# A change to a kernel

A Trainium2 kernel in Tile. Each change is traced through the code before it is run; then its result is given, and at the end why.

## The reference

~~~python
import math
import jax, jax.numpy as jnp
from jax import lax
import numpy as np
D_MODEL = 1024
BATCH = 1
SEQ = 256
DEPTH = 2
N_A = DEPTH // 2
N_B = DEPTH - N_A
N_DENSE = (DEPTH + 1) // 2
N_MOE = DEPTH // 2
CONV_WIDTH = 3
HEAD_DIM = 64
N_HEADS = D_MODEL // (2 * HEAD_DIM)
V_DIM = 2 * HEAD_DIM
D_FF = 256 * ((8 * D_MODEL // 3 + 255) // 256)
N_EXPERTS = 8
TOP_K = 2
D_FF_EXPERT = 7 * D_MODEL // 2
Q_BLOCK = 128
EPS = 1e-6
kernel_name = "yoco_shortconv_diffattn_moe"
def rmsnorm(x, g):
    xf = x.astype(jnp.float32)
    y = xf * lax.rsqrt(jnp.mean(xf * xf, axis=-1, keepdims=True) + EPS)
    return (y * g.astype(jnp.float32)).astype(x.dtype)
def lambda_init(layer_idx_1based):
    return 0.8 - 0.6 * math.exp(-0.3 * (layer_idx_1based - 1))
def swiglu(h, w_gu, w_down):
    gu = h @ w_gu
    g, u = jnp.split(gu, 2, axis=-1)
    return (jax.nn.silu(g) * u) @ w_down
def short_conv_mixer(h, w_in, conv_w, w_out):
    S = h.shape[1]
    bcv = h @ w_in
    b, c, v = jnp.split(bcv, 3, axis=-1)
    u = c * v
    up = jnp.pad(u, ((0, 0), (CONV_WIDTH - 1, 0), (0, 0)))
    z = up[:, 0:S] * conv_w[0]
    for j in range(1, CONV_WIDTH):
        z = z + up[:, j:j + S] * conv_w[j]
    return (b * z) @ w_out
def shared_kv(stream, ln_kv, w_kv, k_norm):
    Bsz, S, _ = stream.shape
    h = rmsnorm(stream, ln_kv)
    kv = h @ w_kv
    k = kv[..., :2 * N_HEADS * HEAD_DIM].reshape(Bsz, S, N_HEADS, 2, HEAD_DIM)
    k = rmsnorm(k, k_norm)
    v = kv[..., 2 * N_HEADS * HEAD_DIM:].reshape(Bsz, S, N_HEADS, V_DIM)
    return k, v
def diff_attention(h, k, v, w_q, q_norm, lam_params, sub_norm, w_o, lam_init):
    Bsz, S, _ = h.shape
    scale = HEAD_DIM ** -0.5
    q = (h @ w_q).reshape(Bsz, S, N_HEADS, 2, HEAD_DIM)
    q = rmsnorm(q, q_norm) * scale
    lp = lam_params.astype(jnp.float32)
    lam = (jnp.exp(jnp.sum(lp[0] * lp[1])) - jnp.exp(jnp.sum(lp[2] * lp[3])) + lam_init)
    n_blk = S // Q_BLOCK
    qb = q.reshape(Bsz, n_blk, Q_BLOCK, N_HEADS, 2, HEAD_DIM).transpose(1, 0, 2, 3, 4, 5)
    kpos = jnp.arange(S)
    def block(args):
        qi, bi = args
        s = jnp.einsum('bqhcd,bkhcd->bhcqk', qi, k).astype(jnp.float32)
        qpos = bi * Q_BLOCK + jnp.arange(Q_BLOCK)
        mask = kpos[None, :] <= qpos[:, None]
        s = jnp.where(mask, s, -jnp.inf)
        p = jax.nn.softmax(s, axis=-1)
        a = p[:, :, 0] - lam * p[:, :, 1]
        return jnp.einsum('bhqk,bkhe->bqhe', a.astype(v.dtype), v)
    o = lax.map(block, (qb, jnp.arange(n_blk)))
    o = o.transpose(1, 0, 2, 3, 4).reshape(Bsz, S, N_HEADS, V_DIM)
    o = rmsnorm(o, sub_norm) * (1.0 - lam_init)
    return o.reshape(Bsz, S, N_HEADS * V_DIM) @ w_o
def moe_swiglu(h, w_router, w_gu_e, w_down_e):
    logits = (h @ w_router).astype(jnp.float32)
    top_v, top_i = lax.top_k(logits, TOP_K)
    gates = jax.nn.softmax(top_v, axis=-1)
    combine = jnp.sum(jax.nn.one_hot(top_i, N_EXPERTS, dtype=jnp.float32) * gates[..., None], axis=-2)
    combine = combine.astype(h.dtype)
    out = jnp.zeros_like(h)
    for e in range(N_EXPERTS):
        out = out + combine[..., e:e + 1] * swiglu(h, w_gu_e[e], w_down_e[e])
    return out
def setup_inputs(seed: int = 0) -> dict:
    key = jax.random.key(seed)
    ks = jax.random.split(key, 24)
    D = D_MODEL
    f32 = jnp.float32
    def nrm(k, shape, scale):
        return jax.random.normal(k, shape, f32) * scale
    def gain(k, shape):
        return 1.0 + 0.02 * jax.random.normal(k, shape, f32)
    kv_width = 2 * N_HEADS * HEAD_DIM + N_HEADS * V_DIM
    return {
        "x": jax.random.normal(ks[0], (BATCH, SEQ, D), f32),
        "ln_mix": gain(ks[1], (DEPTH, D)),
        "ln_ffn": gain(ks[2], (DEPTH, D)),
        "conv_w_in": nrm(ks[3], (N_A, D, 3 * D), D ** -0.5),
        "conv_w": nrm(ks[4], (N_A, CONV_WIDTH, D), CONV_WIDTH ** -0.5),
        "conv_w_out": nrm(ks[5], (N_A, D, D), D ** -0.5),
        "ln_kv": gain(ks[6], (D,)),
        "w_kv": nrm(ks[7], (D, kv_width), D ** -0.5),
        "k_norm": gain(ks[8], (HEAD_DIM,)),
        "attn_w_q": nrm(ks[9], (N_B, D, 2 * N_HEADS * HEAD_DIM), D ** -0.5),
        "q_norm": gain(ks[10], (N_B, HEAD_DIM)),
        "lam_params": nrm(ks[11], (N_B, 4, HEAD_DIM), 0.1),
        "sub_norm": gain(ks[12], (N_B, V_DIM)),
        "attn_w_o": nrm(ks[13], (N_B, N_HEADS * V_DIM, D), (N_HEADS * V_DIM) ** -0.5),
        "ffn_w_gu": nrm(ks[14], (N_DENSE, D, 2 * D_FF), D ** -0.5),
        "ffn_w_down": nrm(ks[15], (N_DENSE, D_FF, D), D_FF ** -0.5),
        "router_w": nrm(ks[16], (N_MOE, D, N_EXPERTS), D ** -0.5),
        "moe_w_gu": nrm(ks[17], (N_MOE, N_EXPERTS, D, 2 * D_FF_EXPERT), D ** -0.5),
        "moe_w_down": nrm(ks[18], (N_MOE, N_EXPERTS, D_FF_EXPERT, D), D_FF_EXPERT ** -0.5),
    }
def reference(x, ln_mix, ln_ffn, conv_w_in, conv_w, conv_w_out, ln_kv, w_kv, k_norm,
              attn_w_q, q_norm, lam_params, sub_norm, attn_w_o, ffn_w_gu, ffn_w_down,
              router_w, moe_w_gu, moe_w_down):
    k_sh = None
    v_sh = None
    for i in range(DEPTH):
        h = rmsnorm(x, ln_mix[i])
        if i < N_A:
            x = x + short_conv_mixer(h, conv_w_in[i], conv_w[i], conv_w_out[i])
        else:
            j = i - N_A
            x = x + diff_attention(h, k_sh, v_sh, attn_w_q[j], q_norm[j], lam_params[j],
                                   sub_norm[j], attn_w_o[j], lambda_init(i + 1))
        h = rmsnorm(x, ln_ffn[i])
        if i % 2 == 0:
            x = x + swiglu(h, ffn_w_gu[i // 2], ffn_w_down[i // 2])
        else:
            x = x + moe_swiglu(h, router_w[i // 2], moe_w_gu[i // 2], moe_w_down[i // 2])
        if i == N_A - 1:
            k_sh, v_sh = shared_kv(x, ln_kv, w_kv, k_norm)
    return x
_drawn_inputs = setup_inputs
def setup_inputs(seed=0):
    import zlib
    import numpy as np
    out = dict(_drawn_inputs(seed))
    spreads = {}
    factors = {'ln_kv': 2.851, 'k_norm': 4.676, 'q_norm': 2.86, 'sub_norm': 3.72}
    for name, (base, spread) in spreads.items():
        noise = np.random.default_rng([zlib.crc32(name.encode()), seed]).standard_normal(out[name].shape)
        drawn = base * np.exp(spread * noise) if base else spread * noise
        out[name] = __import__('jax').numpy.asarray(drawn.astype(out[name].dtype))
    for name, factor in factors.items():
        out[name] = (out[name] * factor).astype(out[name].dtype)
    return out
~~~

## The kernel

This version passes the check below. Parts that the changes do not touch are left out, as marked.

~~~python
import math
from contextlib import ExitStack
from functools import partial
import concourse.bass as bass
import concourse.tile as tile
from concourse import mybir
from concourse._compat import with_exitstack
from concourse.masks import make_identity
F32 = mybir.dt.float32
F32R = mybir.dt.float32r
I32 = mybir.dt.int32
AF = mybir.ActivationFunctionType
ALU = mybir.AluOpType
AX = mybir.AxisListType
PSUM = bass.MemoryType.PSUM
P = 128
EPS = 1e-6
# ... lines 18 to 24 stand in the diff
SLOTS = GROUP * GROUPS
TURNS = [0, 5, 1, 2, 6, 3, 4, 7]
# ... lines 27 to 38 stand in the diff
    128.08, 128.09, 128.14, 128.15, 128.22, 128.24, 128.26, 128.28, 128.23, 128.25, 128.27, 128.29, 121.01, 128.16,
    128.21, 128.07, 128.2]
@with_exitstack
def trunk(ctx: ExitStack, tc: tile.TileContext, x, ln_mix, ln_ffn, conv_w_in, conv_w, conv_w_out,
          ln_kv, w_kv, k_norm, attn_w_q, q_norm, lam_params, sub_norm, attn_w_o, ffn_w_gu,
          ffn_w_down, router_w, moe_w_gu, moe_w_down, out):
    nc = tc.nc
    D = x.shape[2]
    KD = D // P
    NT = x.shape[1] // P
    NE = moe_w_gu.shape[1]
    FE = moe_w_down.shape[2]
    F = ffn_w_down.shape[1]
    PE, ACT, DVE = mybir.EngineType.PE, mybir.EngineType.Activation, mybir.EngineType.DVE
    LAM_INIT = 0.8 - 0.6 * math.exp(-0.3)
    assert NT == 2 and KD == 8
    const = ctx.enter_context(tc.tile_pool(name="const", bufs=1))
    small = ctx.enter_context(tc.tile_pool(name="small", bufs=4))
    psum = ctx.enter_context(tc.tile_pool(name="psum", bufs=4, space=PSUM))
    split = ctx.enter_context(tc.tile_pool(name="split", bufs=SPLIT))
    rawp = ctx.enter_context(tc.tile_pool(name="raw", bufs=RAW))
    hTp = ctx.enter_context(tc.tile_pool(name="hT", bufs=3))
    pairs = ctx.enter_context(tc.tile_pool(name="pairs", bufs=PAIRS))
    rooms = ctx.enter_context(tc.tile_pool(name="rooms", bufs=ROOMS))
    n_ = [0]
    def nm(s):
        n_[0] += 1
        return f"{s}_{n_[0]}"
    def room(*dims, dt=F32, pool=rooms):
        t = pool.tile([P, 2048], F32, tag="raw", name=nm("room"))
        t = t.bitcast(dt) if dt is not F32 else t
        names = "abc"[:len(dims)]
        spec = f"p ({' '.join(names)}) -> p {' '.join(names)}"
        return t[:, :math.prod(dims)].rearrange(spec, **dict(zip(names, dims)))
    def bank(tag="B"):
        return psum.tile([P, 512], F32, tag=tag, name=nm("ps" + tag))
    def bank3(tag="B"):
        return bank(tag).rearrange("p (a b) -> p a b", b=P)
    def col_src(w, c0, n):
        return w.rearrange("(k p) n -> p k n", p=P)[:, :, c0:c0 + n]
    def row_src(w, r0, n):
        return w[r0:r0 + n].rearrange("(k p) n -> p k n", p=P)
    def load(src, pieces=1, pool=None):
        if not isinstance(src, tuple):
            m = src.shape[1] // 2
            src = (src[:, :m], src[:, m:])
        got = []
        for part in src:
            a, b = part.shape[1:]
            v = room(a, b, pool=pool() if pool else rawp)
            s = a // pieces
            for i in range(pieces):
                nc.sync.dma_start(v[:, i * s:(i + 1) * s], part[:, i * s:(i + 1) * s])
            got += [v[:, i] for i in range(a)]
        return got
# ... lines 94 to 100 left out
    def quarter(v, g, place):
# ... lines 102 to 105 left out
        def to_hi(j=None):
            if j is None and g is None:
                nc.scalar.activation(hi[:, :n * b], whole, AF.Copy)
            else:
                for j in range(n) if j is None else [j]:
                    nc.scalar.activation(got[j][0], v[j], AF.Copy, scale=1.0 if g is None else g[:, j:j + 1])
# ... lines 112 to 122 left out
    def quarters(v, g=None):
        places.append(places.pop(0))
        per = max(1, 1024 // v[0].shape[1])
        return [quarter(v[i:i + per], None if g is None else g[:, i:i + per], place)
                for i, place in zip(range(0, len(v), per), places[0])]
    def halves(v, g=None, fine=False, pool=()):
        got = []
        for q, hi, lo in quarters(v, g):
# ... lines 131 to 139 left out
    def run_at(at, i):
        for p, f in at:
            if p == i:
                f()
    def cols(ps, xT, w, outer="k", at=()):
# ... lines 145 to 148 left out
        for i, (t, k) in enumerate(order):
            run_at(at, i)
            xh, xl = xT(t)
            mm3(ps[t][:, :w0], xh[:, k], xl[:, k], *w[k], k == 0, k == n - 1)
    def rows(acc, aT, w, first, last, outer="all", f0=0, at=(), cuts=CUTS):
        n = len(w)
        ts_, hs_ = range(len(acc)), range(len(cuts))
# ... lines 156 to 161 left out
        for i, (t, h, k) in enumerate(seq):
            run_at(at, i)
# ... lines 164 to 166 left out
            mm3(acc[t][h][:, :m], aT[t][0][:, f0 + k], aT[t][1][:, f0 + k], wh, wl,
                first and k == 0, last and k == n - 1)
    xs = [const.tile([P, D], F32, tag=f"x{t}", name=f"x{t}") for t in range(NT)]
    def load_x(t):
        nc.sync.dma_start(xs[t], x[0, t * P:(t + 1) * P, :])
    def rows_of(src):
        return src.rearrange("j (k p) -> (j k) p", p=P)
# ... lines 174 to 177 left out
    w_in0 = load(col_src(conv_w_in[0], 0, 512), 2)
    load_x(1)
    w_in1 = load(col_src(conv_w_in[0], D, 512))
# ... lines 181 to 184 left out
    for i, src in ((0, k_norm), (1, q_norm[0])):
        nc.sync.dma_start(vec_rows[6 * KD + i:6 * KD + i + 1].rearrange("o (c d) -> o c d", c=2),
                          bass.AP(tensor=src.tensor, offset=src.offset, ap=[[0, 1], [0, 2], [1, 64]]))
# ... lines 188 to 194 left out
    def turned(rows_, name):
        n = rows_.shape[0]
        got = const.tile([P, n], F32, tag=name, name=name)
        pw = bank()
# ... lines 199 to 201 left out
    pw = bank()
    for _ in range(WARM):
        nc.tensor.transpose(pw[:, :P], ident, ident)
    neg_lam = const.tile([P, 1], F32, tag="nlam", name="neg_lam")
    def late_consts():
        nc.vector.tensor_scalar(g_q, g_q, 64 ** -0.5, None, op0=ALU.mult)
# ... lines 208 to 217 left out
    def rstd_of(ss, n, scale, pre=None):
        r = small.tile([P, 16], F32, tag="rstd", name=nm("rstd"), bufs=6)[:, :n]
        if pre is not None:
            for _ in range(2):
                nc.gpsimd.tensor_tensor(ss, ss, pre, op=ALU.mult)
        nc.gpsimd.tensor_scalar(r, ss, scale, EPS, op0=ALU.mult, op1=ALU.add)
# ... lines 224 to 230 left out
    def evac_by(hi, lo, ps, g):
        nc.scalar.activation(hi, ps, AF.Copy, scale=g)
        nc.vector.scalar_tensor_tensor(lo, ps, g, hi.bitcast(F32), op0=ALU.mult, op1=ALU.subtract)
    def rms(xt):
        ss = small.tile([P, 1], F32, tag="ss", name=nm("ss"))
        nc.scalar.activation(misc[:, 1], xt, AF.Square, accum_out=ss)
        return rstd_of(ss, 1, 1.0 / D)
    def new_T():
        t = room(2, KD, P, dt=F32R, pool=hTp)
        return t[:, 0], t[:, 1]
    def untransposed(t):
        return t.rearrange("p k n -> p (k n)")
    def residual(acc, t, h):
        s = slice(h * 512, h * 512 + 512)
        nc.vector.tensor_add(xs[t][:, s], acc[t][h], xs[t][:, s])
    def accs(n=NT):
        return [[bank("A") for _ in range(2)] for _ in range(n)]
    class Norm:
        def __init__(self):
            self.hT, self.r = {}, {}
        def half(self, t, b, acc=None):
            if acc:
                residual(acc, t, b)
            if b == 0:
                self.hT[t] = new_T()
# ... lines 256 to 262 left out
        def turn(self, t, b, acc=None):
            def run():
                with tc.high_priority():
                    self.half(t, b, acc)
            return run
        def rms(self, t):
            def run():
                self.r[t] = rms(xs[t])
            return run
    w = conv_w_in[0]
    N = Norm()
    mix = turned(mix_rows, "mix")
    N.half(0, 0)
    N.half(0, 1)
    g_mix0, g_mix1 = mix[:, :KD], mix[:, KD:]
# ... lines 278 to 280 left out
    z_ = [room(2, KD, P, dt=F32R) for _ in range(NT)]
    zT = [(z[:, 0], z[:, 1]) for z in z_]
    bc_, uz_ = room(2, NT, 512), room(2, NT, 512)
    def in_tile(c0, at=(), v=None):
        ps = [bank("A") for _ in range(NT)]
        cols(ps, N.of, halves(load(col_src(w, c0, 512)) if v is None else v, g_mix0), "t", at)
        return ps
    def to_T(src, dst):
        pt = bank3()
        for k in range(4):
            nc.tensor.transpose(pt[:, k], src[:, k * P:(k + 1) * P], ident)
# ... lines 292 to 294 left out
    def conv(h, t, u):
        def run():
            to_T(u[t], uT[:, 4 * h:4 * h + 4, t * P:(t + 1) * P])
            z = uz_[:, 1, t].rearrange("p (j n) -> p j n", n=P)
            for j in range(4):
                k = 4 * h + j
                nc.scalar.activation(z[:, j], uT[:, k, t * P:(t + 1) * P], AF.Copy, scale=cw[2][:, k:k + 1])
# ... lines 302 to 308 left out
    def scaled(ps, i):
        got = [bc_[:, i, t] for t in range(NT)]
        for t in range(NT):
            nc.scalar.activation(got[t], ps[t], AF.Copy, scale=N.r[t])
        return got
    at = [(CONV[0], N.turn(1, 0)), (CONV[1], N.turn(1, 1)), (CONV[2], N.rms(0)), (CONV[3], N.rms(1))]
    for h in range(2):
        b = scaled(in_tile(h * 512, at, None if h else w_in0), 0)
        c = scaled(in_tile(D + h * 512, [(5, to_bT(h, 0, b)), (11, to_bT(h, 1, b))],
                           None if h else w_in1), 1)
        if h == 0:
            vec = turned(vec_rows, "vec")
            g_ffn0, g_ffn1, *cw, g_kv = (vec[:, i * KD:(i + 1) * KD] for i in range(6))
            g_k, g_q, g_o = (vec[:, 6 * KD + i:6 * KD + i + 1] for i in range(3))
        pv = in_tile(2 * D + h * 512)
        u = []
        for t in range(NT):
            ut = uz_[:, 0, t]
            nc.vector.scalar_tensor_tensor(ut, pv[t], N.r[t], c[t], op0=ALU.mult, op1=ALU.mult)
            u.append(ut)
        at = [(3, conv(h, 0, u)), (6, conv(h, 1, u))]
    late_consts()
    acc = accs()
    rows(acc, zT, halves(load(row_src(conv_w_out[0], 0, 512))), True, False, "hh", 0,
         at=[(2, conv(1, 0, u)), (4, conv(1, 1, u))])
    N = Norm()
    rows(acc, zT, halves(load(row_src(conv_w_out[0], 512, 512))), False, True, "hh", 4,
         at=[(10, N.turn(0, 0, acc)), (12, N.turn(0, 1, acc))])
# ... lines 337 to 346 left out
    aT_ = [room(2, 2, 512, dt=F32R) for _ in range(2)]
# ... lines 348 to 350 left out
    for gi, (f, n) in enumerate(groups):
        pg = [bank() for _ in range(NT)]
        v = halves(load(col_src(ffn_w_gu[0], f, n)), g_ffn0)
        if gi == 0:
            cols(pg, N.of, v, "t", [(1, N.turn(1, 0, acc)), (3, N.turn(1, 1, acc)), (8, N.rms(0)),
                                    (12, N.rms(1))])
            acc = accs()
        else:
            cols(pg, N.of, v)
        act = []
        for t in range(NT):
            a = act_[:, 2 * (gi % 2) + t]
            nc.scalar.activation(a[:, :n], pg[t][:, :n], AF.Silu, scale=N.r[t])
            act.append(a)
        pu = [bank() for _ in range(NT)]
        cols(pu, N.of, halves(load(col_src(ffn_w_gu[0], F + f, n)), g_ffn0))
        for t in range(NT):
            nc.vector.scalar_tensor_tensor(act[t][:, :n], pu[t][:, :n], N.r[t], act[t][:, :n],
# ... lines 369 to 373 left out
        if pend:
            rows(acc, pend[0], halves(load(row_src(ffn_w_down[0], pend[1], pend[2]))), gi == 1, False,
                 at=[(4, turn_act)])
# ... lines 377 to 380 left out
    rows(acc, pend[0], halves(load(row_src(ffn_w_down[0], pend[1], pend[2]))), False, True, "hh",
         at=[(10, N2.turn(0, 0, acc)), (12, N2.turn(0, 1, acc))])
    N = N2
# ... lines 384 to 386 left out
    heads = [room(2, 4, NT * P, dt=F32R) for _ in range(3)]
    weights = [None, room(4, 2, NT * P)]
    probs = [None, room(2, 8, P, dt=F32R)]
    values = [room(4, 512, dt=F32R, pool=pairs) for _ in range(2)]
# ... lines 391 to 397 left out
    class Normed:
# ... lines 399 to 406 left out
        def scale(self):
            g, w = self.groups, self.width
            self.kn = local.tile([P, 512], F32, tag="act", name=nm("kn"), bufs=3)
            nc.vector.tensor_tensor(self.kn.rearrange("p (g w) -> p g w", w=w),
                                    self.ps.rearrange("p (g w) -> p g w", w=w),
                                    self.r[:, :, None].to_broadcast([P, g, w]), op=ALU.mult)
        def turn(self, g, hi, lo):
            pt = bank3()
            for k in range(4):
                nc.tensor.transpose(pt[:, k], self.kn[:, k * P:(k + 1) * P], ident)
            evac_by(hi, lo, pt, g)
    class Heads:
        def __init__(self, ps, g, room):
            self.ps, self.g, self.n = ps, g, {}
            self.h, self.l = room[:, 0], room[:, 1]
        def norm(self, t):
            def run():
                self.n[t] = Normed(self.ps[t], 8, 64, N.r[t].to_broadcast([P, 8]))
            return run
        def scale(self, t):
            return lambda: self.n[t].scale()
        def turn(self, t):
            s = slice(t * P, (t + 1) * P)
            return lambda: self.n[t].turn(self.g, self.h[:, :, s], self.l[:, :, s])
    def value(ps, t, room):
        return lambda: evac_by(room[:, 2 * t], room[:, 2 * t + 1], ps[t], N.r[t])
    class Softmax:
        def __init__(self, q, k, t):
            self.q, self.k, self.t, self.nk = q, k, t, (t + 1) * P
            self.mx = small.tile([P, 8], F32, tag="mx", name=nm("mx"))
            self.sm = {}
        def scores(self, h0, n):
            q, k, nk = self.q, self.k, self.nk
            qs = slice(self.t * P, (self.t + 1) * P)
            def run():
                ps = [bank(), bank()]
                for h in range(h0, h0 + n):
                    for c in range(2):
                        d = slice(c * 64, c * 64 + 64)
                        mm3(ps[c][:, (h - h0) * nk:(h - h0 + 1) * nk], q.h[d, h, qs], q.l[d, h, qs],
                            k.h[d, h, :nk], k.l[d, h, :nk], True, True)
                for h in range(h0, h0 + n):
                    for c in range(2):
                        s = weights[self.t][:, h, c]
                        nc.vector.tensor_tensor_reduce(
                            out=s, in0=ps[c][:, (h - h0) * nk:(h - h0 + 1) * nk], in1=mask[:, 2 * P - nk:],
                            scale=1.0, scalar=-3.0e38, op0=ALU.add, op1=ALU.max,
                            accum_out=self.mx[:, 2 * h + c:2 * h + c + 1])
                        self.sm[h, c] = s
            return run
        def join(self):
            nmx = small.tile([P, 8], F32, tag="nmx", name=nm("nmx"))
            nc.vector.tensor_scalar(nmx, self.mx, -1.0, None, op0=ALU.mult)
            se = small.tile([P, 8], F32, tag="se", name=nm("se"))
            for h in range(4):
                for c in range(2):
# ... lines 463 to 468 stand in the diff
            nc.vector.reciprocal(c, se[:, 1::2])
            nc.vector.scalar_tensor_tensor(c, c, neg_lam, se[:, 0::2], op0=ALU.mult, op1=ALU.mult)
            self.c = c
        def combine(self):
            c = self.c
            p0, p1 = (weights[self.t][:, :, i] for i in range(2))
            for h in range(4):
                nc.scalar.activation(self.sm[h, 1], self.sm[h, 1], AF.Copy, scale=c[:, h:h + 1])
            nc.gpsimd.tensor_tensor(p0, p0, p1, op=ALU.add)
        def turn(self):
            n = self.t + 1
            self.ph, self.pl = probs[self.t][:, 0], probs[self.t][:, 1]
            for b in range(n):
                pt = bank3()
                for j in range(4):
                    h, kb = divmod(4 * b + j, n)
                    nc.tensor.transpose(pt[:, j], self.sm[h, 0][:, kb * P:(kb + 1) * P], ident)
                evac(self.ph[:, 4 * b:4 * b + 4], self.pl[:, 4 * b:4 * b + 4], pt)
    mixed = {}
    def mix(sm, v, i):
        def run():
            n = sm.t + 1
            po = bank()
            for h in range(4):
                s = slice(h * P, (h + 1) * P)
                for kb in range(n):
                    vh, vl = v[:, 2 * kb], v[:, 2 * kb + 1]
                    mm3(po[:, s], sm.ph[:, h * n + kb], sm.pl[:, h * n + kb], vh[:, s], vl[:, s],
                        kb == 0, kb == n - 1)
            mixed[i, sm.t] = Normed(po, 4, P, sm.r)
        return run
    def out_s(i, t):
# ... lines 501 to 539 stand in the diff
    def new_room():
        if len(ring_) < len(ORDER):
            i = ORDER[len(ring_)]
            ring_.append(last_x if len(ring_) == ORDER.rindex("X") else room(2048, pool={"X": rooms, "Y": pairs, "B": rawp, "S": split, "H": hTp}[i]))
        ring[0] += 1
        return ring_[(ring[0] - 1) % len(ORDER)]
    def by_rows(t):
        return t.rearrange("p (i n) -> p i n", i=2)
    def gate_up_rooms(w, f, n, up):
        src = w.rearrange("(k p) (two n) -> two k p n", p=P, two=2)[up][:, :, f:f + n]
        return [[(slice(0, n), src[k])] for k in range(KD)]
    def down_rooms(w, f, n, apart=False):
        src = w[f:f + n].rearrange("(r p i) n -> r p i n", p=P, i=2)
        if apart:
            return [[(slice(i * D, i * D + D), src[r][:, i]) for i in range(2)] for r in range(n // 256)]
        return [[(None, src[r])] for r in range(n // 256)]
    def load_room(parts):
        r = new_room()
        for c, src in parts:
            nc.sync.dma_start(by_rows(r) if c is None else r[:, c], src)
        return r
    def in_order(experts_, fast=False):
        late_, later_ = [], []
        for j, (gu, down) in enumerate(experts_):
            for f, n in chunks:
                m = len(late_) // 2
                yield from gate_up_rooms(gu, f, n, 0)
                yield from late_[:m]
                yield from gate_up_rooms(gu, f, n, 1)
                yield from late_[m:] or later_
                later_ = []
                late_ = down_rooms(down, f, n, fast and j == NE - 1 and f + n == FE)
                if fast and j + f == 0:
                    yield from late_[:AT_FIRST]
                    later_ = late_[AT_FIRST:]
                    late_ = []
        yield from late_
    numbers = {}
    def weights_of(e):
        if e == 0:
            return moe_w_gu[0, 0], moe_w_down[0, 0]
        return tuple(w[0, bass.ds(numbers[e], 1)].rearrange("o d n -> (o d) n") for w in (moe_w_gu, moe_w_down))
    def all_rooms():
        return in_order((weights_of(e) for e in range(NE)), True)
    srcs = all_rooms()
# ... lines 585 to 590 stand in the diff
    info = [small.tile([P, 2], F32, tag=f"info{t}", name=f"info{t}", bufs=1) for t in range(NT)]
    for t in range(NT):
        nc.gpsimd.iota(info[t][:, :1], pattern=[[1, 1]], base=t * P + 1, channel_multiplier=1,
                       allow_small_or_imprecise_dtypes=True)
    dram = ctx.enter_context(tc.tile_pool(name="dram", bufs=1, space=bass.MemoryType.DRAM))
    before = dram.tile([NT * P, D], F32, name="before")
    ones = local.tile([P, P], F32, tag="ones", name="ones", bufs=1)
    nc.gpsimd.memset(ones, 1.0)
    lower = local.tile([P, NE, NE], F32, tag="lower", name="lower", bufs=1)
    nc.gpsimd.memset(lower, 1.0)
    nc.gpsimd.affine_select(lower, lower, pattern=[[1, NE], [-1, NE]], compare_op=ALU.is_ge, fill=0.0,
                            base=-1, channel_multiplier=0)
    last_x = room(2048)
    hf = [untransposed(i).bitcast(F32) for i in new_T()]
    keep = room(2, 1024).rearrange("p a b -> p (a b)")
    tri = keep[:, 15 * P:]
    nc.gpsimd.affine_select(tri, ones, pattern=[[1, P]], compare_op=ALU.is_ge, fill=0.0, base=-1,
                            channel_multiplier=-1)
    posm = local.tile([P, NT, NE], F32, tag="posm", name="posm", bufs=1)
    gate = local.tile([P, NT, NE], F32, tag="gate", name="gate", bufs=1)
    ranks = {}
    def lights(key, p=slice(0, P)):
        n = p.stop - p.start
        other = key[p, None, :].to_broadcast([n, NE, NE])
        own = key[p, :, None].to_broadcast([n, NE, NE])
        gt = small.tile([P, NE, NE], F32, tag="gt", name=nm("gt"), bufs=2)
        nc.vector.tensor_tensor(gt[p], other, own, op=ALU.is_gt)
        eq = small.tile([P, NE, NE], F32, tag="eq", name=nm("eq"), bufs=2)
        nc.vector.tensor_tensor(eq[p], other, own, op=ALU.is_equal)
        nc.vector.tensor_mul(eq[p], eq[p], lower[p])
        nc.vector.tensor_add(gt[p], gt[p], eq[p])
        ranks[0] = rank = small.tile([P, NE], F32, tag="rank", name=nm("rank"))
# ... lines 623 to 626 left out
    class Route:
# ... lines 628 to 635 left out
        def turn(self, b):
            self.pt = bank3()
            for k in range(4):
                nc.tensor.transpose(self.pt[:, k], xs[self.t][:, (4 * b + k) * P:(4 * b + k + 1) * P], ident)
        def turned(self, b):
            nc.scalar.activation(self.hf[:, 4 * b:4 * b + 4], self.pt, AF.Copy)
        def rms(self):
            for b in range(2):
                nc.scalar.activation(hf[0][:, :512], xs[self.t][:, b * 512:b * 512 + 512], AF.Square,
                                     accum_out=self.ss[:, b:b + 1])
            nc.gpsimd.tensor_tensor(self.ss[:, 0:1], self.ss[:, 0:1], self.ss[:, 1:2], op=ALU.add)
            self.rstd = rstd_of(self.ss[:, 0:1], 1, 1.0 / D)
            nc.gpsimd.tensor_copy(info[self.t][:, 1:], self.rstd)
        def products(self, b):
            if b == 0:
                self.pl = bank()
# ... lines 652 to 668 left out
        def place(self):
            pp = bank()
# ... lines 671 to 707 left out
    class Gather:
# ... lines 709 to 724 left out
        def out(self, b):
            for j in range(self.n):
# ... lines 727 to 729 left out
                else:
                    nc.scalar.activation(dst, self.ps[b][:, j], AF.Copy, scale=g)
        def turn(self, pb, t, groups):
            o = local.tile([P, P], F32, tag="oh", name=nm("oh"))
            nc.vector.tensor_scalar(o, iota[:, :P], self.pos[t], None, op0=ALU.is_equal)
            self.oh[t] = o
            if groups < GROUPS:
                twice_of(o)
                o = twice
            nc.tensor.transpose(pb[:, t * P:(t + 1) * P], o, ident)
# ... lines 740 to 756 left out
    class Fetch:
# ... lines 758 to 786 left out
            nc.gpsimd.indirect_dma_start(out=rows_[:m], out_offset=None, in_=before[:, :],
                                         in_offset=bass.IndirectOffsetOnAxis(ap=number[:m, :1], axis=0))
        def scale(self):
            self.way = local.tile([P, NT * P], F32, tag="back", name=nm("back"))
            nc.vector.tensor_scalar(self.way, iota, self.mine, None, op0=ALU.is_equal)
            m = self.groups * GROUP
            nc.scalar.activation(rows_[:m], rows_[:m], AF.Copy, scale=self.got[:m, 1:2])
        def turn(self, b):
            pt = misc_[b].rearrange("p (k n) -> p k n", n=P)
            for k in range(4):
                nc.tensor.transpose(pt[:, k], rows_[:, (4 * b + k) * P:(4 * b + k + 1) * P], ident)
            for k in range(4):
                dst, g = self.xe[:, 4 * b + k], g_ffn1[:, 4 * b + k:4 * b + k + 1]
                if k % 2:
                    nc.vector.tensor_scalar(dst, pt[:, k, :SLOTS], g, None, op0=ALU.mult)
                else:
                    nc.scalar.activation(dst, pt[:, k, :SLOTS], AF.Copy, scale=g)
        def first_steps(self):
            return [self.one_hot, self.numbers]
        def last_steps(self):
            return [lambda: (self.scale(), self.turn(0)), lambda: self.turn(1)]
    def pos_of(e):
        return [posm[:, t, e:e + 1] for t in range(NT)]
    xe_ = [keep[:, i * KD * SLOTS:(i + 1) * KD * SLOTS].rearrange("p (k s) -> p k s", s=SLOTS) for i in range(2)]
    every = keep[:, 2 * KD * SLOTS:2 * KD * SLOTS + GROUPS * P].rearrange("p (g n) -> p g n", n=P)
    twice = keep[:, 15 * P:]
    acc2 = accs()
    with tc.manual_schedule(engines={PE, ACT, DVE}):
        W0, W1 = way
        g0 = Gather(pos_of(0), [], AT_ONCE)
        for q in w_[0]:
            q[1]()
# ... lines 819 to 826 stand in the diff
            for _ in range(3 if n == 0 else 0):
                nc.tensor.transpose(pw[:, :P], ident, ident)
            for _ in range(n):
                nc.tensor.matmul(pw[:, :256], ident, xs[0][:, :256], start=True, stop=True)
        gu_, misc_ = [], []
        def take_banks():
            gu_.extend(bank("A") for _ in range(GROUPS))
            misc_.append(bank("A"))
            g0.banks += gu_ + misc_
        events += sorted(zip(ROUTE, (
            *(partial(f, b) for w in way for f in (w.residual, w.turn, w.turned, w.products) for b in range(2)),
            *(f for w in way for f in (w.rms, w.choose, w.place, w.placed, w.gates, w.gated)),
            *(partial(g0.one_hot, t) for t in range(NT)),
            *(partial(g0.products, b, t) for t in range(NT) for b in range(0, KD, AT_ONCE)),
            *(partial(g0.out, b) for b in range(0, KD, AT_ONCE)),
            *(partial(warm, n) for n in N_WARM), take_banks, way[-1].fits)),
            key=lambda e: e[0])
        rows(acc2, oT, of_(7), False, True, "kh", 4, at(7))
        fetch(4)
        run_at(at(8), 0)
    misc_.append(bank("B"))
    acc_ = [bank("B") for _ in range(GROUPS)]
    for g, (a, n) in enumerate(((0, P // 2), (0, P // 2), (P // 2, GROUP))):
        nc.gpsimd.tensor_copy(every[:, g].rearrange("p (j s) -> p j s", s=n),
                              ident[:, None, a:a + n].to_broadcast([P, P // n, n]))
    aT_e = [local.tile([P, 512], F32, tag="a" + i, name=nm("a" + i), bufs=1) for i in "hlm"]
    H = P // 2
    y_, rows_ = (untransposed(t).bitcast(F32) for t in new_T())
    nc.gpsimd.memset(y_[SLOTS:], 0.0)
    nc.gpsimd.memset(rows_[SLOTS:], 0.0)
    class Expert:
        def __init__(self, gather, gates, groups):
            self.gather, self.xe, self.gates, self.groups = gather, gather.xe, gates, range(groups)
        def wide(self, n, rooms_of, at=()):
# ... lines 861 to 863 left out
            for k in range(KD):
                r = rooms_of()
                run_at(at, k)
# ... lines 867 to 872 left out
        def gated(self, n):
            h = n // 4
            self.s = []
            for g in self.groups:
                s = local.tile([P, 512], F32, tag="act", name=nm("act"), bufs=3)
                r = self.gather.r
                nc.scalar.activation(s[:, :h], gu_[g][:, :h], AF.Silu, scale=1.0 if r is None else r[:, g:g + 1])
# ... lines 880 to 889 left out
        def turn(self, n):
            h = n // 4
            for g in reversed(self.groups):
                ps = (misc_ + gu_[2:])[g]
                for c in range(h // P):
                    of = slice(c // 2 * 2 * P + c % 2, (c // 2 + 1) * 2 * P, 2) if n == 2048 else slice(c * P, c * P + P)
                    nc.tensor.transpose(ps[:, c * P:(c + 1) * P], self.s[g][:, of], ident)
                if g == 1:
                    nc.vector.tensor_copy(aT_e[g][:, :h], ps[:, :h])
                else:
                    nc.scalar.activation(aT_e[g][:, :h], ps[:, :h], AF.Copy)
# ... lines 901 to 907 left out
        def down_last(self, n, rooms_of):
            m = n // P
            for i in range(m):
                if i % 2 == 0:
                    r = rooms_of()
                for h in range(2):
                    for g in self.groups:
                        j = 2 * h + (i + g) % 2
                        c = i % 2 * D + h * 512
# ... lines 917 to 931 left out
        def down(self, n, part, rooms_of, first=False, last=False):
            for i in part:
                r = rooms_of()
                for g in self.groups:
                    for j in range(4):
                        c = j % 2 * D + j // 2 * 512
                        nc.tensor.matmul(acc_[g][32 * j:32 * j + 32], self.block(n, g, 2 * i + j % 2), r[:, c:c + 512],
                                         start=first and i == 0, stop=last and i == part[-1])
# ... lines 940 to 954 left out
    def store(c=0, n=D):
        for t in range(NT):
            queue = nc.scalar if t and c + n == D else nc.sync
            queue.dma_start(out[0, t * P:(t + 1) * P, c:c + n], xs[t][:, c:c + n])
    def experts(todo, slots, rooms_of, gates, groups_of, late=None):
        seq = [(e, i) for e in todo for i in range(len(chunks))]
        pend, later, ex = None, [], {}
        for e, i in seq:
            n = chunks[i][1]
            at = {0: [], 1: []}
            if i == 0:
                ex[e] = Expert(slots.pop(e), gates(e), groups_of(e))
            else:
                at[0] += later
            if e == 0 and i == 0:
                at[0] += [*(partial(g0.turn, misc_[1], t, groups_of(0)) for t in range(NT)), lambda: g0.back(misc_[1], groups_of(0)),
                          lambda: None, lambda: g0.factors(misc_[0])]
            if 0 <= e < NE - 1:
                if i == 0:
                    nxt = Fetch([by_turn[t][:, 0, e + 1:e + 2] for t in range(NT)], groups_of(e + 1))
                    at[1] += ([lambda: None] * 3 if e == 0 else []) + nxt.first_steps()
                if i == 1:
                    at[1] += nxt.last_steps()
                    slots[e + 1] = nxt
            def behind(half):
                if pend == () and half:
                    x.down(chunks[0][1], range(AT_FIRST, chunks[0][1] // 256), rooms_of)
                if pend:
                    pe, pi = pend
                    m = chunks[pi][1] // 256
                    part = range(half * (m // 2), (half + 1) * (m // 2))
                    ex[pe].down(chunks[pi][1], part, rooms_of, pi == 0, half == 1 and pi == len(chunks) - 1)
            x = ex[e]
            x.wide(n, rooms_of, [(2 + j, f) for j, f in enumerate(at[0])])
# ... lines 989 to 992 left out
            x.wide(n, rooms_of, [(2 + j, f) for j, f in enumerate(at[1])])
            x.act(n)
            behind(1)
            x.turn(n)
# ... lines 997 to 1021 left out
    def late():
# ... lines 1023 to 1027 left out
        key = small.tile([P, NE], F32, tag="key", name="key", bufs=1)
        nc.vector.tensor_copy(key[:, 1:], cnt[:, 1:])
        nc.vector.memset(key[:, :1], 2.0 * NT * P)
        light = lights(key)
# ... lines 1032 to 1053 left out
    fetch(len(ORDER) - len(ahead))
# ... lines 1055 to 1063 left out
    given, there = list(ahead), (ring[0], list(xe_))
    def program(groups):
        ring[0], xe_[:] = there
        ahead, srcs = list(given), all_rooms()
        for _ in given:
# ... lines 1069 to 1074 left out
    def overflow():
        for more in range(0, NT * P - (GROUPS - 1) * GROUP, SLOTS):
            ctr = small.tile([P, 1], F32, tag="ctr", name=nm("ctr"), bufs=1)
            nc.vector.memset(ctr, 1.0)
            with tc.For_i(0, NE, 1) as i:
# ... lines 1080 to 1082 left out
                after = small.tile([P, NT, NE], F32, tag="after", name=nm("after"), bufs=1)
# ... lines 1084 to 1086 left out
                for j, src in enumerate((after, gate)):
                    nc.vector.tensor_tensor(pg_[:, j], src, me[:, None, :].to_broadcast([P, NT, NE]), op=ALU.mult)
# ... lines 1089 to 1091 left out
                todo = list(in_order([(gu, down)]))
# ... lines 1093 to 1107 left out
_INS = ['x', 'ln_mix', 'ln_ffn', 'conv_w_in', 'conv_w', 'conv_w_out', 'ln_kv', 'w_kv', 'k_norm', 'attn_w_q',
        'q_norm', 'lam_params', 'sub_norm', 'attn_w_o', 'ffn_w_gu', 'ffn_w_down', 'router_w', 'moe_w_gu',
# ... lines 1110 to 1131 left out
~~~

## The check

Each version is built for the chip and then run in the instruction-level simulator with its race detector on. The run must end, and the outputs must be finite and agree with the reference within bounds. A version can fail by a data race, a semaphore race, a deadlock, NaN or inf, wrong values, a read of memory that it has not written, or a refusal by the build. The simulator fills memory that was never written with NaN and refuses most reads of bytes that still belong to an earlier tile. Tile gives a tile its slot at its first write; tiles of one tag take their slots in the order in which the code first writes them, while other ready work may be reordered; a deadlock over slots is found when the kernel is built. The race detector takes semaphore waits and drains, with what follows from them, as order. Queue order serves between TensorE's matmuls and transposes, except in the row-tile case below; on another engine it does not order a compute instruction's write after an earlier compute instruction's read, whatever the distance. It also counts as data races, when nothing orders them, two engines on one PSUM bank and 32-partition quadrant, reads included; two matmuls from different row tiles of one tiling mode into one bank and quadrant; and two Pool instructions in which different Q7 cores both read or both write the same 16 partitions, the cores being counted from each operand's start partition. A wait on an engine's compute instruction covers its earlier compute instructions. Most reads of SBUF or PSUM bytes last written under another tensor's name are refused, padding included.

## Change 1, to the kernel above

~~~diff
--- before.py
+++ after.py
@@ -18,7 +18,7 @@
 NEG = -1e30
 CUTS = [(0, 512), (512, 512)]
 SPLIT, RAW, ROOMS, PAIRS = 4, 5, 7, 5
-ORDER = "BBYYYXXXBBXXBYYSSSSXHH"
+ORDER = "YYYBBXXXBBXXBYYSSSSXHH"
 WARM, N_WARM = 14, (0, 1, 1)
 GROUP, GROUPS, AT_ONCE = 32, 3, 2
 AT_FIRST = 6
@@ -27,12 +27,12 @@
 LIGHT = 5
 CONV = [6, 7, 10, 13]
 ATTENTION = [
-    0, 4, 7, 15, 9, 19.01, 21.01, 27.01, 26, 26.01, 27, 32.01, 32, 34, 39, 41, 42, 44, 49, 46, 46.01, 54, 55, 75.03,
-    68, 40, 53.02, 52, 70, 56, 63.01, 56.01, 64, 66.02, 72.01, 71, 75.02, 75.04, 75.05, 75.06, 76, 81.02, 86, 90.01,
-    89, 98, 72, 81.01, 92.01, 100, 76.01, 83, 82.01, 93, 92, 98.01, 96.01, 103, 103.01, 105.01, 105, 118, 10, 10.01,
-    11, 17.01, 17, 19, 20, 21, 27.02, 31, 27.03, 31.02, 31.01, 33, 37, 37.01, 41.01, 41.02, 48, 48.02, 48.01, 48.03,
-    53, 53.01, 61, 63, 63.02, 63.03, 64.01, 66.01, 66, 67, 75, 75.01, 78, 79, 79.01, 81, 82, 83.01, 89.01, 90, 94,
-    94.01, 94.02, 94.03, 95, 96, 105.02, 111, 111.01, 111.03, 111.02, 111.04, 114, 114.01]
+    0, 4, 7, 15, 9, 19.01, 21.01, 27.01, 26, 28, 27, 32.01, 32, 34, 39, 41, 42, 50, 53.5, 65, 46.01, 48.01, 53, 57,
+    66.3, 74, 78.2, 40, 49.5, 52, 70, 56, 63.01, 56.01, 64, 66.02, 72.01, 71, 75.02, 75.04, 76.5, 79, 84, 76.6,
+    81.02, 86, 89.5, 91.5, 89, 98, 72, 81.01, 88.5, 100, 77, 83, 82.01, 93, 92, 98.01, 96.01, 103, 102.5, 105.01,
+    105, 118, 10, 10.01, 11, 17.01, 17, 19, 20, 21, 27.02, 31, 27.03, 31.02, 31.01, 33, 37, 37.01, 41.01, 41.02, 44,
+    44.01, 46, 46.005, 48, 48.005, 58, 58.01, 60, 60.01, 62, 62.01, 64.01, 64.02, 75, 75.01, 76, 76.001, 78, 78.01,
+    80, 80.01, 90, 90.01, 94, 94.01, 94.02, 94.03, 95, 96, 105.02, 111, 111.01, 111.03, 111.02, 111.04, 114, 114.01]
 ROUTE = [
     121, 124, 122, 124.01, 122.01, 125, 124.02, 125.01, 124.03, 128.0, 125.03, 128.05, 127, 128.06, 128.02, 128.1,
     128.11, 125.02, 128.01, 128.03, 128.3, 128.31, 128.12, 128.13, 128.17, 128.18, 128.32, 128.33, 128.04, 128.19,
@@ -463,6 +463,9 @@
                     j = 2 * h + c
                     s = self.sm[h, c]
                     nc.scalar.activation(s, s, AF.Exp, bias=nmx[:, j:j + 1], accum_out=se[:, j:j + 1])
+            self.se = se
+        def joined(self):
+            se = self.se
             self.r = small.tile([P, 4], F32, tag=f"r{self.t}", name=nm("r"), bufs=2)
             nc.vector.reciprocal(self.r, se[:, 0::2])
             c = small.tile([P, 4], F32, tag="c", name=nm("c"))
@@ -501,39 +504,6 @@
         return lambda: mixed[i, t].scale()
     def out_T(i, t):
         return lambda: mixed[i, t].turn(g_o, oT[t][0][:, 4 * i:4 * i + 4], oT[t][1][:, 4 * i:4 * i + 4])
-    wq = attn_w_q[0]
-    src = [(w_kv, 0, g_kv), (wq, 0, g_mix1), (w_kv, 512, g_kv), (wq, 512, g_mix1), (w_kv, D, g_kv),
-           (w_kv, D + 512, g_kv)]
-    ps_ = [[bank("A") for _ in range(NT)] for _ in src]
-    w_ = [quarters(load(col_src(w, c, 512)), g) for w, c, g in src]
-    w_ += [quarters(load(row_src(attn_w_o[0], f, 512))) for f in (0, 512)]
-    k0, q0, k1, q1 = (Heads(ps_[i], g, heads[r]) for i, g, r in ((0, g_k, 0), (1, g_q, 1), (2, g_k, 2), (3, g_q, 0)))
-    s00, s01, s10, s11 = (Softmax(q, k, t) for q, k in ((q0, k0), (q1, k1)) for t in range(NT))
-    v0, v1 = values
-    oT = [new_T() for _ in range(NT)]
-    def part(i, j, f):
-        return lambda: w_[i][j][f]()
-    events = (
-        N.turn(1, 0, acc), N.turn(1, 1, acc), N.rms(0), N.rms(1),
-        k0.norm(0), k0.norm(1), k0.scale(0), k0.turn(0), k0.scale(1), k0.turn(1),
-        q0.norm(0), q0.norm(1), q0.scale(0), q0.turn(0), q0.scale(1), q0.turn(1),
-        s00.scores(0, 4), s00.join, s00.combine, s01.scores(0, 2), s01.scores(2, 2), s01.join, s01.combine,
-        s00.turn, s01.turn,
-        k1.norm(0), k1.norm(1), k1.scale(0), k1.turn(0), k1.scale(1), k1.turn(1),
-        q1.norm(0), q1.norm(1), q1.scale(0), q1.turn(0), q1.scale(1), q1.turn(1),
-        s10.scores(0, 4), s10.join, s10.combine, s11.scores(0, 2), s11.scores(2, 2), s11.join, s11.combine,
-        s10.turn, s11.turn,
-        value(ps_[4], 0, v0), value(ps_[4], 1, v0), value(ps_[5], 0, v1), value(ps_[5], 1, v1),
-        mix(s00, v0, 0), mix(s01, v0, 0), out_s(0, 0), out_T(0, 0), out_s(0, 1), out_T(0, 1),
-        mix(s10, v1, 1), mix(s11, v1, 1), out_s(1, 0), out_T(1, 0), out_s(1, 1), out_T(1, 1),
-        *(part(i, j, f) for i in range(1, 8) for j in range(4) for f in (1, 2)))
-    events = list(zip(ATTENTION, events))
-    def at(i):
-        n = {8: 16, 10: 16}.get(i, 1)
-        return [((math.floor(p) - 16 * i) // n, f) for p, f in sorted(events, key=lambda e: e[0])
-                if 16 * i <= p < 16 * i + 16]
-    def of_(i):
-        return [p for q in w_[i] for p in q[0]]
     chunks = [(f, min(2048, FE - f)) for f in range(0, FE, 2048)]
     ring, ahead = [0], []
     ring_ = []
@@ -585,6 +555,41 @@
     def fetch(n):
         for _ in range(n):
             ahead.append(load_room(next(srcs)))
+    wq = attn_w_q[0]
+    src = [(w_kv, 0, g_kv), (wq, 0, g_mix1), (w_kv, 512, g_kv), (wq, 512, g_mix1), (w_kv, D, g_kv),
+           (w_kv, D + 512, g_kv)]
+    ps_ = [[bank("A") for _ in range(NT)] for _ in src]
+    w_ = [quarters(load(col_src(w, c, 512)), g) for w, c, g in src[:2]]
+    fetch(3)
+    w_ += [quarters(load(col_src(w, c, 512)), g) for w, c, g in src[2:]]
+    w_ += [quarters(load(row_src(attn_w_o[0], f, 512))) for f in (0, 512)]
+    k0, q0, k1, q1 = (Heads(ps_[i], g, heads[r]) for i, g, r in ((0, g_k, 0), (1, g_q, 1), (2, g_k, 2), (3, g_q, 0)))
+    s00, s01, s10, s11 = (Softmax(q, k, t) for q, k in ((q0, k0), (q1, k1)) for t in range(NT))
+    v0, v1 = values
+    oT = [new_T() for _ in range(NT)]
+    def part(i, j, f):
+        return lambda: w_[i][j][f]()
+    events = (
+        N.turn(1, 0, acc), N.turn(1, 1, acc), N.rms(0), N.rms(1),
+        k0.norm(0), k0.norm(1), k0.scale(0), k0.turn(0), k0.scale(1), k0.turn(1),
+        q0.norm(0), q0.norm(1), q0.scale(0), q0.turn(0), q0.scale(1), q0.turn(1),
+        s00.scores(0, 4), s00.join, s00.joined, s00.combine, s01.scores(0, 2), s01.scores(2, 2), s01.join, s01.joined, s01.combine,
+        s00.turn, s01.turn,
+        k1.norm(0), k1.norm(1), k1.scale(0), k1.turn(0), k1.scale(1), k1.turn(1),
+        q1.norm(0), q1.norm(1), q1.scale(0), q1.turn(0), q1.scale(1), q1.turn(1),
+        s10.scores(0, 4), s10.join, s10.joined, s10.combine, s11.scores(0, 2), s11.scores(2, 2), s11.join, s11.joined, s11.combine,
+        s10.turn, s11.turn,
+        value(ps_[4], 0, v0), value(ps_[4], 1, v0), value(ps_[5], 0, v1), value(ps_[5], 1, v1),
+        mix(s00, v0, 0), mix(s01, v0, 0), out_s(0, 0), out_T(0, 0), out_s(0, 1), out_T(0, 1),
+        mix(s10, v1, 1), mix(s11, v1, 1), out_s(1, 0), out_T(1, 0), out_s(1, 1), out_T(1, 1),
+        *(part(i, j, f) for i in range(1, 8) for j in range(4) for f in (1, 2)))
+    events = list(zip(ATTENTION, events))
+    def at(i):
+        n = {8: 16, 10: 16}.get(i, 1)
+        return [((math.floor(p) - 16 * i) // n, f) for p, f in sorted(events, key=lambda e: e[0])
+                if 16 * i <= p < 16 * i + 16]
+    def of_(i):
+        return [p for q in w_[i] for p in q[0]]
     iota = local.tile([P, NT * P], F32, tag="iota", name="iota", bufs=1)
     nc.gpsimd.iota(iota, pattern=[[1, NT * P]], base=1, channel_multiplier=0,
                    allow_small_or_imprecise_dtypes=True)
@@ -819,8 +824,7 @@
             q[2]()
         for i in range(6):
             cols(ps_[i], N.of, of_(i), "t", at(i))
-        fetch(2)
-        fetch(12)
+        fetch(11)
         rows(acc2, oT, of_(6), True, False, "hk", 0, at(6))
         def warm(n):
             pw = bank()
~~~

### Trace

1. The hunks in order.
 - `ORDER` goes from `BBYYYXXX…` to `YYYBBXXX…`. This touches the rooms of `pairs` (Y) and `raw` (B).
 - `ATTENTION` gets new times and four more entries.
 - `join` is cut into `join` and `joined`, with `self.se` kept between them (tags `se`, `r{t}`, `c`).
 - The attention setup moves below `fetch`, with `fetch(3)` between the loads of weights 1 and 2.
 - After the six `cols`, `fetch(2)` and `fetch(12)` become `fetch(11)`.

2. Fetch counts. Before: 2 + 12, then 4 after `rows(...of_(7)...)`, which makes 18. After: 3 + 11 + 4 = 18. The later `fetch(len(ORDER) - len(ahead))` takes 22 − 18 = 4 both times. In the new string Y stands at 0–2, B at 3–4, X at 5–7, B at 8–9, X at 10–11, B at 12, Y at 13–14, S at 15–18, X at 19, H at 20–21. `ORDER.rindex("X")` is 19 as before, so `last_x` is first needed after its definition. The counts agree.

3. Are the names ready at the early `fetch(3)`? It uses `srcs`, `load_room`, `new_room`, `chunks` and `weights_of(0)`. All are defined above the new place, and expert 0 needs no entry of `numbers`. The three rooms come from `gate_up_rooms` for k = 0, 1, 2 and read kernel inputs only. Names close.

4. Does the early use of `pairs` lead to a slot cycle? The pool has 5 slots. Three Y rooms are first written at `fetch(3)` and stay live into the experts. `values` needs two more, which makes 5. Room 13 is first written by `fetch(11)` and waits for a release of v0, last read by `mix(s01, v0, 0)` at 83, which is earlier in code than `fetch(11)`. That closes for the printed users. Whether the quarters of `w_` also draw on `pairs` depends on `places`, whose lines are left out. The new part times for weight 4 are 58, 60, 62, 64, the very steps after which weight 3's quarters are spent (48 + 8 + 2 = 58 and so on), so slots appear to have been counted. No verdict rests on this.

5. The split of `join`. `joined` reads `self.se`, written by the Exp activations of `join`. Times: s00 50 then 53.5, s01 53 then 57, s10 76.5 then 79, s11 86 then 89.5. `combine` reads `self.c` at 65, 66.3, 84 and 91.5, after each `joined`. `se` has four buffers for four Softmax objects. `self.r` is read by `mix` at 77, 83, 96.01 and 103, after `joined`. This closes.

6. Alignment of `ATTENTION` with `events`. The non-part events are 4 + 6 + 6 + 9 + 2 + 6 + 6 + 9 + 2 + 4 + 12 = 66. The 66th time is 118, and the next is 10, the first part time. So the zip gives: s00 scores 42, join 50, joined 53.5, combine 65. It gives s01 scores 46.01 and 48.01, join 53, joined 57, combine 66.3. Then `s00.turn` is 74 and `s01.turn` is 78.2, and `k1.norm(0)` is 40, right for bank `ps_[2][0]`, finished after step 39. Later come s10 scores 75.04, join 76.5, joined 79, combine 84. For s11: scores(0, 2) 76.6, scores(2, 2) 81.02, join 86, joined 89.5, combine 91.5. The turns are 89 and 98.

7. Banks of tag A. `ps_[4][0]` opens at 64 and needs `k1.scale(0)` at 52. `ps_[4][1]` opens at 72 and needs 56. `ps_[5]` opens at 80 and 88 and needs 66.02 and 71. `value(ps_[5], 0, v1)` at 88.5 runs at step 88, after t = 0 ended with step 87. All close.

8. Are the shared `weights` rooms free when they are rewritten? `weights = [None, room(4, 2, NT * P)]` is indexed by `self.t`, so s01 and s11 share `weights[1]`. `scores` writes `s = weights[self.t][:, h, c]`, and `turn` reads `self.sm[h, 0]`, a view of the same bytes. For t = 0, `s00.turn` at 74 precedes `s10.scores` at 75.04, which closes.

9. For t = 1, `s11.scores(0, 2)` is at 76.6 and `s01.turn` at 78.2. In `at(4)` the steps are 76 − 64 = 12 and 78 − 64 = 14. The sort by p and `run_at` put the scores two steps earlier. With the old times the scores stood at 76 and `s01.turn` at 68, which was safe. `s11.scores(0, 2)` overwrites heads 0 and 1, both c, of `weights[1]` by `tensor_tensor_reduce`. Then `s01.turn` transposes `self.sm[h, 0]`: for heads 0 and 1 that is s11's raw masked score, not the combined probability of s01. Heads 2 and 3 survive, since `scores(2, 2)` comes at 81.02.

10. Does anything catch this as a race? Both writes and reads go through the one tile `weights[1]` in code order, so Tile orders the new write after `combine` at 66.3 and the transposes after the new write. There is no missing wait. The bytes are legally written and simply the wrong ones.

11. What do the wrong bytes hold? The scores are `ps + mask`, with `in1=mask[:, 2 * P - nk:]`. The building of `mask` is left out, but `NEG = -1e30` is the printed constant suited to it. Exp has not run on them, because `s11.join` is at 86. With that mask, `mix(s01, v0, 0)` at 83 multiplies about −1e30 by values, giving magnitudes near 1e30 in `po` for nearly every query row. `Normed(po, 4, P, sm.r)` then forms a norm, whose body is left out. A square of 1e30 is 1e60, beyond fp32, so inf arises in the sum of squares, and the rsqrt may make NaN of it. If the mask were milder, the output would be finite and wrong.

12. Forecast. The fault in step 9 is certain on every schedule, since code order fixes it. The slot question in step 4 is only possible and rests on unseen lines. The overwritten probabilities carry masked scores into the sub-norm, so overflow is expected on the way, with finite wrong values as the alternative.

Verdict before the run: it produces NaN or inf (chance of passing: 5 in 100).

### Result

The version produced NaN or inf.

~~~text
NonfiniteError: dt.float32@psB_409_3186_set:[[512, 128], [1, 512]]_acted has 32512 nonfinite elements, 49.609375%
~~~

## Trying a fix

Step 9 found it. The 32512 nonfinite elements equal 127 × 256: heads 0 and 1 of every query except the last, which masks nothing. Likely the activation is `Normed` squaring `mix(s01, v0, 0)`'s bank. The repair places `s01.turn` before `s11.scores(0, 2)` at 76.6.

~~~diff
--- before.py
+++ after.py
@@ -29,5 +29,5 @@
 ATTENTION = [
     0, 4, 7, 15, 9, 19.01, 21.01, 27.01, 26, 28, 27, 32.01, 32, 34, 39, 41, 42, 50, 53.5, 65, 46.01, 48.01, 53, 57,
-    66.3, 74, 78.2, 40, 49.5, 52, 70, 56, 63.01, 56.01, 64, 66.02, 72.01, 71, 75.02, 75.04, 76.5, 79, 84, 76.6,
+    66.3, 74, 76.55, 40, 49.5, 52, 70, 56, 63.01, 56.01, 64, 66.02, 72.01, 71, 75.02, 75.04, 76.5, 79, 84, 76.6,
     81.02, 86, 89.5, 91.5, 89, 98, 72, 81.01, 88.5, 100, 77, 83, 82.01, 93, 92, 98.01, 96.01, 103, 102.5, 105.01,
     105, 118, 10, 10.01, 11, 17.01, 17, 19, 20, 21, 27.02, 31, 27.03, 31.02, 31.01, 33, 37, 37.01, 41.01, 41.02, 44,
~~~

At 76.55 `s01.turn` reads `weights[1]` after `combine` at 66.3 and before the scores at 76.6 rewrite it; `mix` at 83 still follows. The list keeps its length. Its two B banks are now taken before the bank of `mix(s00, v0, 0)` at 77, so fewer are opened while that one is held. The other shared rooms, `weights[0]`, `probs` and `heads[0]`, are rewritten after their last reads. A later fault hidden by the overflow, perhaps in the room order, remains possible. Chance of passing: 86 in 100.

The patched version passed the check.

The pass confirms that reading `weights[1]` for s01 before `s11.scores(0, 2)` rewrites it is enough under this check; the patched version was not run on a chip. It does not confirm that the overflow arose in `Normed`, whose body is left out and was guessed at. The patch cures the fault and gives up the late place of `s01.turn` at 78.2. Moving `s11.scores(0, 2)` past 78.2, still before `s11.join` at 86, would also put the read before the write.

## Why change 1 failed

The rule comes from the code: a shared room must be read for its present owner before its next writer in code order. Tile keeps the accesses in the order in which they are written, so no wait can put a late read back. Before the change, `s01.turn` at 68 stood ahead of `s11.scores(0, 2)` at 76. A chip would compute the same wrong sums, since program order fixes them; not run.

The trace in hindsight. The forecast was right. Step 9 decided it, comparing 76.6 with 78.2 through the shared `weights[1]`; its old times, 76 and 68, recount correctly. Step 11 rested on left-out lines, the building of `mask` and the body of `Normed`; the run bears out that nonfinite values arose, but not the line where they did. Step 4's unseen `places` stays unread, but the patched version keeps the same `ORDER`, `fetch(3)` and weight-4 times and was built, so no slot cycle exists there in the build.

To carry over. When event times are retuned in a schedule where two objects share a room by index, pair each new first write with the previous owner's last read and compare their times, because for conflicting accesses to one tile Tile preserves whatever order the code emits.
